# Second feed-forward product reworked to token-major Strassen with 512-wide outputs, residual kept in place, and the on-chip buffer pools re-divided

A Trainium2 kernel in Tile, reviewed for correctness before it was run.

## The reference

~~~python
import jax, jax.numpy as jnp
from jax import lax
import numpy as np
D_MODEL = 2048
BATCH = 1
SEQ = 512
DEPTH = 1
CHUNK = 64
Q_BLOCK = 128
SB_HEADS = 8
SB_HEAD_DIM = 128
SB_WIDTH = SB_HEADS * SB_HEAD_DIM
SGU_GROUPS = 8
SGU_GROUP_DIM = 128
SGU_WIDTH = SGU_GROUPS * SGU_GROUP_DIM
SGU_LEN = 128
D_FF = 4 * D_MODEL
IN_COLS = 3 * SB_WIDTH + 2 * SGU_WIDTH + 2 * D_MODEL
EPS = 1e-6
kernel_name = "hybrid_stickbreak_sgu_block"
def rms_norm(x, g):
    xf = x.astype(jnp.float32)
    y = xf * lax.rsqrt(jnp.mean(xf * xf, axis=-1, keepdims=True) + EPS)
    return (y * g.astype(jnp.float32)).astype(x.dtype)
def layer_norm(x, g, b):
    xf = x.astype(jnp.float32)
    mu = jnp.mean(xf, axis=-1, keepdims=True)
    xc = xf - mu
    y = xc * lax.rsqrt(jnp.mean(xc * xc, axis=-1, keepdims=True) + EPS)
    return (y * g.astype(jnp.float32) + b.astype(jnp.float32)).astype(x.dtype)
def stick_breaking_attention(q, k, v):
    seq = q.shape[2]
    scale = SB_HEAD_DIM ** -0.5
    outs = []
    for blk in range(seq // Q_BLOCK):
        q0 = blk * Q_BLOCK
        kend = q0 + Q_BLOCK
        qb = q[:, :, q0:kend].astype(jnp.float32)
        kb = k[:, :, :kend].astype(jnp.float32)
        vb = v[:, :, :kend]
        z = jnp.einsum('bhtd,bhsd->bhts', qb, kb) * scale
        t_idx = q0 + jnp.arange(Q_BLOCK)[:, None]
        s_idx = jnp.arange(kend)[None, :]
        past = s_idx < t_idx
        log_keep = jnp.where(past, jax.nn.log_sigmoid(-z), 0.0)
        tail = lax.cumsum(log_keep, axis=3, reverse=True) - log_keep
        log_a = jax.nn.log_sigmoid(z) + tail
        a = jnp.where(past, jnp.exp(log_a), 0.0)
        outs.append(jnp.einsum('bhts,bhsd->bhtd', a.astype(v.dtype), vb))
    return jnp.concatenate(outs, axis=2)
def spatial_gating(u, v, ln_g, ln_b, w_s, b_s):
    bsz, seq, _ = v.shape
    v = layer_norm(v, ln_g, ln_b)
    vc = v.reshape(bsz, seq // SGU_LEN, SGU_LEN, SGU_GROUPS, SGU_GROUP_DIM)
    pos = jnp.arange(SGU_LEN)
    mask = (pos[None, :] // CHUNK) <= (pos[:, None] // CHUNK)
    w = jnp.where(mask[None], w_s, jnp.zeros_like(w_s))
    mixed = jnp.einsum('gij,bcjgd->bcigd', w, vc) + b_s.T[:, :, None]
    return u * mixed.reshape(bsz, seq, SGU_WIDTH)
def setup_inputs(seed: int = 0) -> dict:
    key = jax.random.key(seed)
    ks = jax.random.split(key, 16)
    f32 = jnp.float32
    nrm = lambda k, shape, s: jax.random.normal(k, shape, f32) * s
    return {
        "x": nrm(ks[0], (BATCH, SEQ, D_MODEL), 1.0),
        "g_mix": 1.0 + nrm(ks[1], (DEPTH, D_MODEL), 0.05),
        "w_in": nrm(ks[2], (DEPTH, D_MODEL, IN_COLS), D_MODEL ** -0.5),
        "g_q": 1.0 + nrm(ks[3], (DEPTH, SB_HEADS, SB_HEAD_DIM), 0.05),
        "g_k": 1.0 + nrm(ks[4], (DEPTH, SB_HEADS, SB_HEAD_DIM), 0.05),
        "sgu_ln_g": 1.0 + nrm(ks[5], (DEPTH, SGU_WIDTH), 0.05),
        "sgu_ln_b": nrm(ks[6], (DEPTH, SGU_WIDTH), 0.02),
        "w_spatial": nrm(ks[7], (DEPTH, SGU_GROUPS, SGU_LEN, SGU_LEN), SGU_LEN ** -0.5),
        "b_spatial": 1.0 + nrm(ks[8], (DEPTH, SGU_GROUPS, SGU_LEN), 0.05),
        "w_oa": nrm(ks[9], (DEPTH, SB_WIDTH, D_MODEL), SB_WIDTH ** -0.5),
        "w_ob": nrm(ks[10], (DEPTH, SGU_WIDTH, D_MODEL), SGU_WIDTH ** -0.5),
        "w_out": nrm(ks[11], (DEPTH, D_MODEL, D_MODEL), D_MODEL ** -0.5),
        "g_ff": 1.0 + nrm(ks[12], (DEPTH, D_MODEL), 0.05),
        "w_ff1": nrm(ks[13], (DEPTH, D_MODEL, D_FF), D_MODEL ** -0.5),
        "w_ff2": nrm(ks[14], (DEPTH, D_FF, D_MODEL), D_FF ** -0.5),
    }
def reference(x, g_mix, w_in, g_q, g_k, sgu_ln_g, sgu_ln_b, w_spatial, b_spatial,
              w_oa, w_ob, w_out, g_ff, w_ff1, w_ff2):
    bsz, seq, _ = x.shape
    splits = [SB_WIDTH, 2 * SB_WIDTH, 3 * SB_WIDTH,
              3 * SB_WIDTH + SGU_WIDTH, 3 * SB_WIDTH + 2 * SGU_WIDTH,
              3 * SB_WIDTH + 2 * SGU_WIDTH + D_MODEL]
    for l in range(DEPTH):
        h = rms_norm(x, g_mix[l])
        proj = h @ w_in[l]
        q, k, v_sb, u, v_sg, gate_a, gate_b = jnp.split(proj, splits, axis=-1)
        q = rms_norm(q.reshape(bsz, seq, SB_HEADS, SB_HEAD_DIM), g_q[l])
        k = rms_norm(k.reshape(bsz, seq, SB_HEADS, SB_HEAD_DIM), g_k[l])
        v_sb = v_sb.reshape(bsz, seq, SB_HEADS, SB_HEAD_DIM)
        o = stick_breaking_attention(q.transpose(0, 2, 1, 3), k.transpose(0, 2, 1, 3),
                                     v_sb.transpose(0, 2, 1, 3))
        y_a = o.transpose(0, 2, 1, 3).reshape(bsz, seq, SB_WIDTH) @ w_oa[l]
        u = jax.nn.gelu(u, approximate=False)
        v_sg = jax.nn.gelu(v_sg, approximate=False)
        s = spatial_gating(u, v_sg, sgu_ln_g[l], sgu_ln_b[l], w_spatial[l], b_spatial[l])
        y_b = s @ w_ob[l]
        merged = jax.nn.sigmoid(gate_a) * y_a + jax.nn.sigmoid(gate_b) * y_b
        x = x + merged @ w_out[l]
        h2 = rms_norm(x, g_ff[l])
        x = x + jnp.square(jax.nn.relu(h2 @ w_ff1[l])) @ w_ff2[l]
    return x
_drawn_inputs = setup_inputs
def setup_inputs(seed=0):
    import zlib
    import numpy as np
    out = dict(_drawn_inputs(seed))
    spreads = {}
    factors = {'g_q': 7.947, 'g_k': 7.617, 'sgu_ln_g': 3.799, 'sgu_ln_b': 8.0, 'b_spatial': 3.626}
    for name, (base, spread) in spreads.items():
        noise = np.random.default_rng([zlib.crc32(name.encode()), seed]).standard_normal(out[name].shape)
        drawn = base * np.exp(spread * noise) if base else spread * noise
        out[name] = __import__('jax').numpy.asarray(drawn.astype(out[name].dtype))
    for name, factor in factors.items():
        out[name] = (out[name] * factor).astype(out[name].dtype)
    return out
~~~

## The kernel before

This version passed the check below.

~~~python
import collections
from contextlib import ExitStack
import concourse.bass as bass
import concourse.tile as tile
from concourse import mybir
from concourse.masks import make_identity
from concourse._compat import with_exitstack
F32 = mybir.dt.float32
F32R = mybir.dt.float32r
AF = mybir.ActivationFunctionType
ALU = mybir.AluOpType
AX = mybir.AxisListType
P = 128
D = 2048
S = 512
NTB = S // P
KT = D // P
HEADS = 8
SBW = 1024
SGW = 1024
GROUPS = 8
DFF = 4 * D
EPS = 1e-6
CK = 2
W = 512
@with_exitstack
def tile_hybrid_layer(ctx: ExitStack, tc: tile.TileContext, x, g_mix, w_in, g_q, g_k, ln_g, ln_b,
                      w_sp, b_sp, w_oa, w_ob, w_out, g_ff, w_ff1, w_ff2, out):
    nc = tc.nc
    const = ctx.enter_context(tc.tile_pool(name="const", bufs=1))
    wpool = ctx.enter_context(tc.tile_pool(name="wpool", bufs=3))
    small = ctx.enter_context(tc.tile_pool(name="small", bufs=8))
    slots = ctx.enter_context(tc.tile_pool(name="slots", bufs=81))
    ps_acc = ctx.enter_context(tc.tile_pool(name="ps_acc", bufs=5, space=bass.MemoryType.PSUM))
    ps_aux = ctx.enter_context(tc.tile_pool(name="ps_aux", bufs=3, space=bass.MemoryType.PSUM))
    def slot(name, dt=F32):
        return slots.tile([P, 512], dt, name=name, tag="slot")
    def acc(name):
        return ps_acc.tile([P, 512], F32, name=name, tag="acc")
    def aux(name):
        return ps_aux.tile([P, 512], F32, name=name, tag="aux")
    def tiny(n, name):
        return small.tile([P, n], F32, name=name, tag=f"tiny{n}")
    def f32(ap):
        return ap.bitcast(F32)
    def mm3(o, lh, rh, start, stop, **kw):
        nc.tensor.matmul(o, lhsT=lh[0], rhs=rh[0], start=start, stop=False, **kw)
        nc.tensor.matmul(o, lhsT=lh[0], rhs=rh[1], start=False, stop=False, **kw)
        nc.tensor.matmul(o, lhsT=lh[1], rhs=rh[0], start=False, stop=stop, **kw)
    state = {"load": None}
    behind = collections.deque()
    def step():
        if behind:
            behind.popleft()()
    def flush():
        while behind:
            step()
    def weight(wap, kt, c0, w=W):
        ck = CK * W // w
        raw = wpool.tile([P, ck, w], F32, name="w_raw", tag="w_raw", bufs=3)
        state["load"] = nc.sync.dma_start(
            out=raw, in_=wap[kt * P:(kt + ck) * P, c0:c0 + w].rearrange("(k p) c -> p k c", p=P))
        hi = wpool.tile([P, ck, w], F32R, name="w_hi", tag="w_piece", bufs=6)
        nc.scalar.copy(out=hi, in_=raw)
        lo = wpool.tile([P, ck, w], F32R, name="w_lo", tag="w_piece", bufs=6)
        nc.vector.tensor_tensor(out=lo, in0=raw, in1=f32(hi), op=ALU.subtract)
        return hi, lo
    def split(src, name, scale=None):
        hi, lo = slot(name + "_hi", F32R), slot(name + "_lo", F32R)
        split_to(hi, lo, src, scale)
        return hi, lo
    def split_to(hi, lo, src, scale=None):
        if scale is None:
            nc.scalar.copy(out=hi, in_=src)
            nc.vector.tensor_tensor(out=lo, in0=src, in1=f32(hi), op=ALU.subtract)
        else:
            nc.scalar.activation(out=hi, in_=src, func=AF.Copy, scale=scale)
            nc.vector.scalar_tensor_tensor(out=lo, in0=src, scalar=scale, in1=f32(hi),
                                           op0=ALU.mult, op1=ALU.subtract)
    early = []
    def by_token(wap, c0, lhs, nk, evac, name):
        o = [acc(name) for _ in range(NTB)]
        for kt in range(0, nk, CK):
            hi, lo = early.pop() if early else weight(wap, kt, c0)
            for tb in range(NTB):
                for k in range(CK):
                    a = [part[:, tb * P:(tb + 1) * P] for part in lhs(kt + k)]
                    mm3(o[tb], a, (hi[:, k, :], lo[:, k, :]), kt + k == 0, kt + k == nk - 1)
            step()
        for tb in range(NTB):
            evac(tb, o[tb])
    def by_column(wap, c0, rhs, nk, evac, name, w=W):
        o = [acc(name) for _ in range(w // P)]
        ck = CK * W // w
        for kt in range(0, nk, ck):
            hi, lo = weight(wap, kt, c0, w)
            for c in range(w // P):
                for k in range(ck):
                    a = [part[:, k, c * P:(c + 1) * P] for part in (hi, lo)]
                    mm3(o[c], a, rhs(kt + k), kt + k == 0, kt + k == nk - 1)
            for _ in range(ck // CK):
                step()
        for c in range(w // P):
            evac(c, o[c])
    def strassen(wap, r0, c0, rhs, evac):
        KH = 4
        half = []
        for h in range(2):
            raw = wpool.tile([P, KH, 2, P], F32, name="w_raw", tag="w_raw", bufs=3)
            state["load"] = nc.sync.dma_start(
                out=raw.rearrange("p k h c -> p k (h c)"),
                in_=wap[r0:r0 + 2 * KH * P, c0:c0 + 2 * P].rearrange("(k h p) c -> h p k c", p=P, h=2)[h])
            half.append(raw)
        w11, w21 = half[0][:, :, 0, :], half[0][:, :, 1, :]
        w12, w22 = half[1][:, :, 0, :], half[1][:, :, 1, :]
        sums = [wpool.tile([P, 2, KH, P], F32, name="w_sum", tag="w_piece", bufs=6) for _ in range(2)]
        sa, sc, sd, sb = sums[0][:, 0], sums[0][:, 1], sums[1][:, 0], sums[1][:, 1]
        for o, a, b in ((sa, w11, w21), (sc, sa, w22), (sd, sc, w12), (sb, w21, w22)):
            nc.gpsimd.tensor_tensor(out=o, in0=a, in1=b, op=ALU.add)
        banks = [acc("q") for _ in range(4)]
        for w, name, b, first, last in ((w11, "y11", 0, True, False), (w12, "y21", 1, True, True),
                                        (sa, "m7", 2, True, False), (sc, "m6", 0, False, False),
                                        (sd, "y22", 3, True, True), (w22, "m4", 2, False, True),
                                        (sb, "m5", 0, False, True)):
            both = wpool.tile([P, 2, KH, P], F32R, name="w_both", tag="w_piece", bufs=6)
            split_to(both[:, 0], both[:, 1], w)
            o = banks[b][:, :2 * P]
            for k in range(KH):
                mm3(o, (both[:, 0, k, :], both[:, 1, k, :]), rhs(k, name), first and k == 0, k == KH - 1,
                    skip_group_check=True)
            evac(name, o)
    warm = const.tile([P, 1], F32, name="warm")
    nc.gpsimd.memset(warm, 0.0)
    nc.scalar.activation(out=warm, in_=warm, func=AF.Sigmoid)
    ident = const.tile([P, P], F32, name="ident")
    make_identity(nc, ident)
    ones = const.tile([P, P], F32, name="ones")
    nc.gpsimd.memset(ones, 1.0)
    past = const.tile([P, P], F32, name="past")
    nc.gpsimd.memset(past, 1.0)
    nc.gpsimd.affine_select(out=past, in_=past, compare_op=ALU.is_gt, fill=0.0, base=0,
                            pattern=[[-1, P]], channel_multiplier=1)
    later = const.tile([P, P], F32, name="later")
    nc.gpsimd.memset(later, 0.0)
    nc.gpsimd.affine_select(out=later, in_=later, compare_op=ALU.is_gt,
                            fill=1.0, base=0, pattern=[[-1, P]], channel_multiplier=1)
    mhalf = const.tile([P, 4], F32, name="mhalf")
    nc.gpsimd.memset(mhalf, -0.5)
    def rsqrt(ms, n, name):
        r = tiny(n, name)
        nc.gpsimd.tensor_tensor(out=r, in0=ms, in1=mhalf[:, :n], op=ALU.pow)
        return r
    gm = const.tile([16, P], F32, name="gm")
    nc.sync.dma_start(out=gm, in_=g_mix.rearrange("o (k p) -> (o k) p", p=P))
    gains = const.tile([32, P], F32, name="gains")
    gT = const.tile([P, 16], F32, name="gT")
    gT2 = const.tile([P, 32], F32, name="gT2")
    def turn_gains(src, dst):
        n = src.shape[0]
        gp = aux("gp")
        nc.tensor.transpose(out=gp[:, :n], in_=src, identity=ident[:n, :n])
        nc.vector.tensor_copy(out=dst, in_=gp[:, :n])
    def load_gains():
        nc.sync.dma_start(out=gains[0:16, :], in_=g_ff.rearrange("o (k p) -> (o k) p", p=P))
        nc.sync.dma_start(out=gains[16:24, :], in_=g_q[0])
        nc.sync.dma_start(out=gains[24:32, :], in_=g_k[0])
    ss = const.tile([P, NTB, 7], F32, name="ss")
    rstd = const.tile([P, NTB], F32, name="rstd")
    rstd_b = const.tile([P, S], F32, name="rstd_b")
    xq = {}
    hT = []
    def load_xk(kt):
        t = slot("xk")
        nc.sync.dma_start(out=t.rearrange("p (b c) -> p b c", b=NTB),
                          in_=x[:, kt * P:(kt + 1) * P].rearrange("(b p) c -> p b c", p=P))
        for tb in range(NTB):
            xq[tb, kt] = t[:, tb * P:(tb + 1) * P]
        xq[kt] = t
    def load_x(q):
        for tb in range(NTB):
            t = slot("xq")
            nc.sync.dma_start(out=t, in_=x[tb * P:(tb + 1) * P, q * 512:(q + 1) * 512])
            for c in range(4):
                xq[tb, 4 * q + c] = t[:, c * P:(c + 1) * P]
            xq["r", tb, q] = t
    def squares(q):
        if q == 0:
            for kt in range(4):
                sq = slot("sq")
                nc.scalar.activation(out=sq, in_=xq[kt], func=AF.Square)
                nc.vector.tensor_reduce(out=ss[:, :, kt:kt + 1], in_=sq.rearrange("p (b c) -> p b c", b=NTB),
                                        axis=AX.X, op=ALU.add)
        else:
            for tb in range(NTB):
                sq = slot("sq")
                nc.scalar.activation(out=sq, in_=xq["r", tb, q], func=AF.Square,
                                     accum_out=ss[:, tb, 3 + q:4 + q])
    def hT_of(k):
        if k == len(hT):
            t = aux("xT")
            for tb in range(NTB):
                nc.tensor.transpose(out=t[:, tb * P:(tb + 1) * P], in_=xq[tb, k], identity=ident)
            hT.append(split(t, "hT", gT[:, k:k + 1]))
        return hT[k]
    def scale_of_x():
        ms = tiny(4, "ms")
        nc.vector.tensor_reduce(out=ms, in_=ss, axis=AX.X, op=ALU.add)
        nc.vector.tensor_scalar(out=ms, in0=ms, scalar1=1.0 / D, scalar2=EPS, op0=ALU.mult, op1=ALU.add)
        nc.gpsimd.tensor_tensor(out=rstd, in0=ms, in1=mhalf, op=ALU.pow)
    def along(r, r_b):
        rp = aux("rp")
        for tb in range(NTB):
            dg = slot("dg")
            nc.vector.tensor_scalar(out=dg[:, :P], in0=ident, scalar1=r[:, tb:tb + 1], scalar2=None,
                                    op0=ALU.mult)
            nc.tensor.matmul(rp[:, tb * P:(tb + 1) * P], lhsT=ones, rhs=dg[:, :P], start=True, stop=True)
        nc.vector.tensor_copy(out=r_b, in_=rp)
    load_xk(0)
    turn_gains(gm, gT)
    load_xk(1)
    early.append(weight(w_in[0], 0, 0))
    load_xk(2)
    load_xk(3)
    behind.extend([lambda: load_x(1), lambda: load_x(2), lambda: (load_x(3), squares(0), load_gains()),
                   lambda: squares(1), lambda: squares(2), lambda: squares(3), scale_of_x,
                   lambda: turn_gains(gains, gT2),
                   lambda: along(rstd, rstd_b)])
    win = w_in[0]
    oT = [None] * HEADS
    scale = float(P) ** -0.5
    def heads_of(c0, g0, half, name):
        n, parts = [], []
        def evac(tb, o):
            raw = slot(name + "_raw")
            nc.scalar.activation(out=raw, in_=o, func=AF.Copy, scale=rstd[:, tb:tb + 1])
            sq = slot("sq")
            nc.gpsimd.tensor_tensor(out=sq, in0=raw, in1=raw, op=ALU.mult)
            m = tiny(4, "m")
            nc.vector.tensor_reduce(out=m, in_=sq.rearrange("p (h d) -> p h d", d=P), axis=AX.X,
                                    op=ALU.add)
            nc.vector.tensor_scalar(out=m, in0=m, scalar1=1.0 / P, scalar2=EPS, op0=ALU.mult,
                                    op1=ALU.add)
            r = rsqrt(m, 4, "r")
            raw3 = raw.rearrange("p (h d) -> p h d", d=P)
            nc.vector.tensor_tensor(out=raw3, in0=raw3, in1=r.unsqueeze(2).to_broadcast([P, 4, P]),
                                    op=ALU.mult)
            n.append(raw)
        by_token(win, c0 + half * W, hT_of, KT, evac, name)
        def head(h):
            t = aux(name + "T")
            for tb in range(NTB):
                nc.tensor.transpose(out=t[:, tb * P:(tb + 1) * P], in_=n[tb][:, h * P:(h + 1) * P],
                                    identity=ident)
            g = g0 + half * 4 + h
            parts.append(split(t, name + "T", gT2[:, g:g + 1]))
        behind.extend([lambda h=h: head(h) for h in range(4)])
        return parts
    def attention(half, qT, kT, v):
        a, aT = {}, {}
        def weights(h):
            room = {0: ("a", 384), 1: ("b", 0), 2: ("a", 0), 3: ("c", 0)}
            beta = {k: slot("beta") for k in "abc"}
            for tb in (3, 2, 1, 0):
                n = (tb + 1) * P
                key, c = room[tb]
                z = aux("z")
                mm3(z[:, :n], [q[:, tb * P:n] for q in qT[h]], [k[:, :n] for k in kT[h]], True, True)
                b = beta[key][:, c:c + n]
                keep = slot("keep")
                nc.scalar.activation(out=keep[:, :n], in_=z[:, :n], func=AF.Sigmoid, scale=-scale)
                nc.scalar.activation(out=b, in_=z[:, :n], func=AF.Sigmoid, scale=scale)
                nc.vector.tensor_tensor(out=keep[:, n - P:n], in0=keep[:, n - P:n], in1=later, op=ALU.max)
                rest = slot("rest")
                nc.vector.tensor_tensor_scan(out=rest[:, :n][:, ::-1], data0=keep[:, :n][:, ::-1],
                                             data1=keep[:, :n][:, ::-1], initial=1.0,
                                             op0=ALU.mult, op1=ALU.min)
                nc.gpsimd.tensor_tensor(out=b[:, n - P:], in0=b[:, n - P:], in1=past, op=ALU.mult)
                nc.vector.tensor_tensor(out=b[:, :n - 1], in0=b[:, :n - 1], in1=rest[:, 1:n], op=ALU.mult)
                a[h, tb] = b
        def turn(h):
            hi = {k: slot("aT_hi", F32R) for k in "abc"}
            lo = {k: slot("aT_lo", F32R) for k in "abc"}
            for sb in range(NTB):
                t = aux("aT")
                for tb in range(sb, NTB):
                    nc.tensor.transpose(out=t[:, tb * P:(tb + 1) * P],
                                        in_=a[h, tb][:, sb * P:(sb + 1) * P], identity=ident)
                key, c = {0: ("a", 0), 1: ("b", 0), 2: ("c", 0), 3: ("b", 384)}[sb]
                n = S - sb * P
                parts = hi[key][:, c:c + n], lo[key][:, c:c + n]
                split_to(*parts, t[:, sb * P:])
                aT[h, sb] = parts
        def product(h):
            o = aux("o")
            for sb in range(NTB):
                mm3(o[:, sb * P:], [p[:, h * P:(h + 1) * P] for p in v[sb]], aT[h, sb],
                    sb == 0, sb == NTB - 1)
            oT[half * 4 + h] = split(o, "oT")
        steps = [[(weights, 0)], [], [(weights, 1)], [(turn, 0)], [(weights, 2)], [(product, 0), (turn, 1)], [(weights, 3)], [(product, 1), (turn, 2)], [], [(product, 2), (turn, 3)], [], [(product, 3)]]
        return [lambda fs=fs: [f(h) for f, h in fs] for fs in steps]
    for half in range(2):
        qT = heads_of(0, 16, half, "q")
        kT = heads_of(SBW, 24, half, "k")
        v = []
        by_token(win, 2 * SBW + half * W, hT_of, KT,
                 lambda tb, o, v=v: v.append(split(o, "v", rstd[:, tb:tb + 1])), "v")
        behind.extend(attention(half, qT, kT, v))
    def gate(c0, name):
        g = []
        def evac(c, o):
            s = slot(name)
            nc.vector.tensor_tensor(out=s, in0=o, in1=rstd_b, op=ALU.mult)
            nc.scalar.activation(out=s, in_=s, func=AF.Sigmoid)
            g.append(s)
        by_column(win, c0, hT_of, KT, evac, name)
        return g
    GA = 3 * SBW + 2 * SGW
    merged_a = []
    ga = [gate(GA, "ga"), gate(GA + W, "ga")]
    flush()
    for j in range(D // W):
        g = ga[j] if j < 2 else gate(GA + j * W, "ga")
        def evac_a(c, o):
            m = slot("merged_a")
            nc.vector.tensor_tensor(out=m, in0=o, in1=g[c], op=ALU.mult)
            merged_a.append(m)
        by_column(w_oa[0], j * W, lambda k: oT[k], SBW // P, evac_a, "ya")
    vg = {}
    VS = 3 * SBW + SGW
    for half in range(2):
        def evac_v(tb, o):
            t = slot("vg")
            nc.scalar.activation(out=t, in_=o, func=AF.Gelu, scale=rstd[:, tb:tb + 1])
            vg[tb, half] = t
        by_token(win, VS + half * W, hT_of, KT, evac_v, "vg")
    ref = state["load"]
    lng, lnb = [], []
    with tc.issue_after(ref.ins):
        for half in range(2):
            for src, dst, nm in ((ln_g, lng, "lng"), (ln_b, lnb, "lnb")):
                t = slot(nm)
                nc.sync.dma_start(out=t, in_=src[:, half * W:(half + 1) * W].to_broadcast([P, W]))
                dst.append(t)
    vn = {}
    def normed(tb):
        st = tiny(12, "st")
        for half in range(2):
            nc.vector.bn_stats(out=st[:, half * 6:half * 6 + 6], in_=vg[tb, half])
        mv = tiny(2, "mv")
        nc.vector.bn_aggr(out=mv, in_=st)
        ve = tiny(1, "ve")
        nc.vector.tensor_scalar(out=ve, in0=mv[:, 1:2], scalar1=EPS, scalar2=None, op0=ALU.add)
        r = rsqrt(ve, 1, "r")
        for half in range(2):
            t = vg[tb, half]
            y = slot("y")
            nc.vector.tensor_scalar(out=y, in0=t, scalar1=mv[:, 0:1], scalar2=r, op0=ALU.subtract,
                                    op1=ALU.mult)
            nc.gpsimd.tensor_tensor(out=y, in0=y, in1=lng[half], op=ALU.mult)
            nc.gpsimd.tensor_tensor(out=y, in0=y, in1=lnb[half], op=ALU.add)
            vn[tb, half] = split(y, "vn")
    behind.extend([lambda tb=tb: normed(tb) for tb in range(NTB)])
    u = []
    for half in range(2):
        def evac_u(c, o):
            t = slot("u")
            nc.vector.tensor_tensor(out=t, in0=o, in1=rstd_b, op=ALU.mult)
            nc.scalar.activation(out=t, in_=t, func=AF.Gelu)
            u.append(t)
        by_column(win, 3 * SBW + half * W, hT_of, KT, evac_u, "u")
    wsT = []
    with tc.issue_after(ref.ins):
        ws, bs = [], []
        for half in range(2):
            t = slot("ws")
            nc.sync.dma_start(out=t.rearrange("p (g j) -> p g j", g=4),
                              in_=w_sp[0, half * 4:half * 4 + 4].rearrange("g i j -> i g j"))
            ws.append(t)
            t = slot("bs")
            nc.sync.dma_start(out=t, in_=b_sp.rearrange("o g i -> o (g i)")[:, half * W:(half + 1) * W]
                              .to_broadcast([P, W]))
            bs.append(t)
    def spatial(half):
        t = aux("wsT")
        for g in range(4):
            nc.tensor.transpose(out=t[:, g * P:(g + 1) * P], in_=ws[half][:, g * P:(g + 1) * P],
                                identity=ident)
        m = slot("wsm")
        nc.vector.tensor_copy(out=m[:64, :], in_=t[:64, :])
        m3 = m.rearrange("p (g i) -> p g i", g=4)
        nc.vector.memset(m3[64:, :, :64], 0.0)
        nc.vector.tensor_copy(out=m3[64:, :, 64:],
                              in_=t.rearrange("p (g i) -> p g i", g=4)[64:, :, 64:])
        for i in range(2):
            pair = slot("wsp", F32R)
            p3 = pair.rearrange("p (g h i) -> p g h i", g=2, h=2)
            split_to(p3[:, :, 0, :], p3[:, :, 1, :], m3[:, 2 * i:2 * i + 2, :])
            wsT.append(pair)
    sT = []
    def mixed(g):
        half, c = g // 4, (g % 4) * P
        both = wsT[g // 2][:, (g % 2) * 2 * P:(g % 2 + 1) * 2 * P]
        t = slot("smix")
        for pair in range(2):
            o = aux("mix").rearrange("p (b h i) -> p b h i", b=2, h=2)
            for b in range(2):
                vh, vl = (p[:, c:c + P] for p in vn[pair * 2 + b, half])
                nc.tensor.matmul(o[:, b].rearrange("p h i -> p (h i)"), lhsT=vh, rhs=both, start=True,
                                 stop=False)
                nc.tensor.matmul(o[:, b, 1], lhsT=vl, rhs=both[:, :P], start=False, stop=True)
            t3 = t[:, pair * 2 * P:(pair + 1) * 2 * P].rearrange("p (b i) -> p b i", b=2)
            nc.vector.tensor_tensor(out=t3, in0=o[:, :, 1, :], in1=bs[half][:, c:c + P].unsqueeze(1)
                                    .to_broadcast([P, 2, P]), op=ALU.add)
            nc.vector.tensor_tensor(out=t3, in0=o[:, :, 0, :], in1=t3, op=ALU.add)
        nc.gpsimd.tensor_tensor(out=t, in0=t, in1=u[g], op=ALU.mult)
        sT.append(split(t, "sT"))
    flush()
    behind.extend([lambda: spatial(0), lambda: spatial(1)])
    behind.extend([lambda g=g: mixed(g) for g in range(GROUPS)])
    gb = [gate(GA + D, "gb"), gate(GA + D + W, "gb")]
    mT = []
    for j in range(D // W):
        g = gb.pop(0) if gb else gate(GA + D + j * W, "gb")
        flush()
        def evac_b(c, o):
            m = slot("merged")
            nc.vector.tensor_tensor(out=m, in0=o, in1=g[c], op=ALU.mult)
            nc.gpsimd.tensor_tensor(out=m, in0=m, in1=merged_a[j * 4 + c], op=ALU.add)
            mT.append(split(m, "mT"))
        by_column(w_ob[0], j * W, lambda k: sT[k], SGW // P, evac_b, "yb")
    x2 = {}
    x2T = []
    h2T = []
    ss2 = const.tile([P, NTB, 4], F32, name="ss2")
    for j in range(D // W):
        def evac_x(tb, o):
            t = x2[tb, j]
            nc.vector.tensor_tensor(out=t, in0=o, in1=t, op=ALU.add)
            sq = slot("sq")
            nc.scalar.activation(out=sq, in_=t, func=AF.Square, accum_out=ss2[:, tb, j:j + 1])
        ref = state["load"]
        with tc.issue_after(ref.ins):
            for tb in range(NTB):
                t = slot("x2")
                nc.sync.dma_start(out=t, in_=x[tb * P:(tb + 1) * P, j * W:(j + 1) * W])
                x2[tb, j] = t
        by_token(w_out[0], j * W, lambda k: mT[k], KT, evac_x, "xo")
        def turned(c, j=j):
            t = aux("x2T")
            for tb in range(NTB):
                nc.tensor.transpose(out=t[:, tb * P:(tb + 1) * P], in_=x2[tb, j][:, c * P:(c + 1) * P],
                                    identity=ident)
            k = j * 4 + c
            keep = slot("x2T")
            nc.scalar.copy(out=keep, in_=t)
            x2T.append(keep)
            h2T.append(split(t, "h2T", gT2[:, k:k + 1]))
        behind.extend([lambda c=c, turned=turned: turned(c) for c in range(4)])
    ms2 = tiny(4, "ms2")
    nc.vector.tensor_reduce(out=ms2, in_=ss2, axis=AX.X, op=ALU.add)
    nc.vector.tensor_scalar(out=ms2, in0=ms2, scalar1=1.0 / D, scalar2=EPS, op0=ALU.mult, op1=ALU.add)
    rstd2 = rsqrt(ms2, 4, "rstd2")
    behind.append(lambda: along(rstd2, rstd_b))
    HS = S // 2
    PAIRS = 4
    chunks = DFF // (PAIRS * 2 * P)
    def hidden(f, p):
        act = []
        def evac_f(c, o):
            t = slot("relu")
            nc.vector.scalar_tensor_tensor(out=t, in0=o, scalar=0.0, in1=rstd_b, op0=ALU.max, op1=ALU.mult)
            nc.scalar.activation(out=t, in_=t, func=AF.Square)
            act.append(t)
        by_column(w_ff1[0], (f * PAIRS + p) * 2 * P, lambda k: h2T[k], KT, evac_f, "f1", w=2 * P)
        return act
    def factors(act):
        y11, y12, y21, y22 = act[0][:, :HS], act[0][:, HS:], act[1][:, :HS], act[1][:, HS:]
        ta, tb = slot("m"), slot("m")
        m7, m6, m4, m5 = ta[:, :HS], ta[:, HS:], tb[:, :HS], tb[:, HS:]
        nc.gpsimd.tensor_tensor(out=m7, in0=y12, in1=y22, op=ALU.subtract)
        nc.gpsimd.tensor_tensor(out=m6, in0=m7, in1=y11, op=ALU.subtract)
        nc.gpsimd.tensor_tensor(out=m4, in0=y21, in1=m6, op=ALU.add)
        nc.gpsimd.tensor_tensor(out=m5, in0=y11, in1=y12, op=ALU.subtract)
        y = {}
        for name, src in (("y11", y11), ("y21", y21), ("m7", m7), ("m6", m6), ("y22", y22),
                          ("m4", m4), ("m5", m5)):
            t = slot("ys", F32R)
            y[name] = (t[:, :HS], t[:, HS:])
            split_to(*y[name], src)
        return y
    early = hidden(0, 0)
    for f in range(chunks):
        ys = [factors(early)]
        ys += [factors(hidden(f, p)) for p in range(1, PAIRS)]
        if f < chunks - 1:
            early = hidden(f + 1, 0)
        for j in range(D // (2 * P)):
            ca, cb = x2T[2 * j], x2T[2 * j + 1]
            a11, a12, a21, a22 = ca[:, :HS], ca[:, HS:], cb[:, :HS], cb[:, HS:]
            takes = {"y11": [(a11, ALU.add)], "y21": [(a11, ALU.add)], "m7": [(a22, ALU.add)],
                     "m6": [(a21, ALU.subtract)], "y22": [(a12, ALU.add)], "m4": [(a21, ALU.add)],
                     "m5": [(a22, ALU.subtract), (a12, ALU.add)]}
            def evac_y(name, o):
                for a, op in takes[name]:
                    nc.vector.tensor_tensor(out=a, in0=a, in1=o, op=op)
            strassen(w_ff2[0], f * PAIRS * 2 * P, j * 2 * P, lambda k, name: ys[k][name], evac_y)
            if f == chunks - 1:
                for pb in range(2):
                    t = aux("xo")
                    for b in range(2):
                        for c in range(2):
                            tb = pb * 2 + b
                            nc.tensor.transpose(out=t[:, (b * 2 + c) * P:(b * 2 + c + 1) * P],
                                                in_=(ca, cb)[c][:, tb * P:(tb + 1) * P], identity=ident)
                    r = slot("out")
                    nc.scalar.copy(out=r, in_=t)
                    nc.sync.dma_start(
                        out=out[pb * 2 * P:(pb + 1) * 2 * P, j * 2 * P:(j + 1) * 2 * P]
                        .rearrange("(b p) c -> p b c", p=P),
                        in_=r.rearrange("p (b c) -> p b c", b=2))
_INS = ["x", "g_mix", "w_in", "g_q", "g_k", "sgu_ln_g", "sgu_ln_b", "w_spatial", "b_spatial",
        "w_oa", "w_ob", "w_out", "g_ff", "w_ff1", "w_ff2"]
def kernel(**inputs):
    import numpy as np
    import concourse.bacc as bacc
    from concourse.bass_utils import run_bass_kernel_spmd as run
    nc = bacc.Bacc("TRN2", target_bir_lowering=False, num_devices=1)
    arrays, args = {}, {}
    for name in _INS:
        a = np.ascontiguousarray(inputs[name])
        arrays[f"in_{name}_dram"] = a
        args[name] = nc.dram_tensor(f"in_{name}_dram", a.shape, mybir.dt.from_np(a.dtype),
                                    kind="ExternalInput").ap()
    out = nc.dram_tensor("out_0_dram", (S, D), F32, kind="ExternalOutput").ap()
    args["x"] = args["x"][0]
    with tile.TileContext(nc, schedule_with_timeline_sim=True) as tc:
        tile_hybrid_layer(tc, *[args[n] for n in _INS], out)
    r = run(nc, [arrays], core_ids=[0])
    return r.results[0]["out_0_dram"].reshape(1, S, D)
~~~

## The change

The second feed-forward product now uses the activations as the stationary operand and streams 512 weight columns, so its output arrives token-major. It accumulates straight into the `x2` tiles, which removes the `x2T` copies and the final transposes. Each Strassen call covers 512 hidden rows by 1024 output columns, forms most weight sums in place, and takes its raw quarters from a new `whole` pool. That pool reuses the space of a `spare` pool, which earlier holds part of `hT` and the last four `mT` pairs.

~~~diff
--- before.py
+++ after.py
@@ -22,20 +22,24 @@
 DFF = 4 * D
 EPS = 1e-6
 CK = 2
 W = 512
+SLOTS = 72
+SPARE = 10
 @with_exitstack
 def tile_hybrid_layer(ctx: ExitStack, tc: tile.TileContext, x, g_mix, w_in, g_q, g_k, ln_g, ln_b,
                       w_sp, b_sp, w_oa, w_ob, w_out, g_ff, w_ff1, w_ff2, out):
     nc = tc.nc
     const = ctx.enter_context(tc.tile_pool(name="const", bufs=1))
     wpool = ctx.enter_context(tc.tile_pool(name="wpool", bufs=3))
     small = ctx.enter_context(tc.tile_pool(name="small", bufs=8))
-    slots = ctx.enter_context(tc.tile_pool(name="slots", bufs=81))
+    slots = ctx.enter_context(tc.tile_pool(name="slots", bufs=SLOTS))
+    before = ExitStack()
+    spare = before.enter_context(tc.tile_pool(name="spare", bufs=SPARE))
     ps_acc = ctx.enter_context(tc.tile_pool(name="ps_acc", bufs=5, space=bass.MemoryType.PSUM))
     ps_aux = ctx.enter_context(tc.tile_pool(name="ps_aux", bufs=3, space=bass.MemoryType.PSUM))
-    def slot(name, dt=F32):
-        return slots.tile([P, 512], dt, name=name, tag="slot")
+    def slot(name, dt=F32, pool=slots):
+        return pool.tile([P, 512], dt, name=name, tag="slot")
     def acc(name):
         return ps_acc.tile([P, 512], F32, name=name, tag="acc")
     def aux(name):
         return ps_aux.tile([P, 512], F32, name=name, tag="aux")
@@ -64,10 +68,10 @@
         nc.scalar.copy(out=hi, in_=raw)
         lo = wpool.tile([P, ck, w], F32R, name="w_lo", tag="w_piece", bufs=6)
         nc.vector.tensor_tensor(out=lo, in0=raw, in1=f32(hi), op=ALU.subtract)
         return hi, lo
-    def split(src, name, scale=None):
-        hi, lo = slot(name + "_hi", F32R), slot(name + "_lo", F32R)
+    def split(src, name, scale=None, pool=slots):
+        hi, lo = slot(name + "_hi", F32R, pool), slot(name + "_lo", F32R, pool)
         split_to(hi, lo, src, scale)
         return hi, lo
     def split_to(hi, lo, src, scale=None):
         if scale is None:
@@ -101,35 +105,45 @@
             for _ in range(ck // CK):
                 step()
         for c in range(w // P):
             evac(c, o[c])
-    def strassen(wap, r0, c0, rhs, evac):
-        KH = 4
-        half = []
-        for h in range(2):
-            raw = wpool.tile([P, KH, 2, P], F32, name="w_raw", tag="w_raw", bufs=3)
+    def strassen(wap, r0, c0, lhs, evac):
+        KH = 2
+        def piece(name):
+            return wpool.tile([P, KH, W], F32R, name=name, tag="w_piece", bufs=6)
+        def whole(name):
+            return state["whole"].tile([P, KH, W], F32, name=name, tag="whole")
+        def quarter(h, c):
+            raw = whole("w_raw")
             state["load"] = nc.sync.dma_start(
-                out=raw.rearrange("p k h c -> p k (h c)"),
-                in_=wap[r0:r0 + 2 * KH * P, c0:c0 + 2 * P].rearrange("(k h p) c -> h p k c", p=P, h=2)[h])
-            half.append(raw)
-        w11, w21 = half[0][:, :, 0, :], half[0][:, :, 1, :]
-        w12, w22 = half[1][:, :, 0, :], half[1][:, :, 1, :]
-        sums = [wpool.tile([P, 2, KH, P], F32, name="w_sum", tag="w_piece", bufs=6) for _ in range(2)]
-        sa, sc, sd, sb = sums[0][:, 0], sums[0][:, 1], sums[1][:, 0], sums[1][:, 1]
-        for o, a, b in ((sa, w11, w21), (sc, sa, w22), (sd, sc, w12), (sb, w21, w22)):
+                out=raw, in_=wap[r0:r0 + 2 * KH * P, c0 + c * W:c0 + (c + 1) * W]
+                .rearrange("(k h p) c -> h p k c", p=P, h=2)[h])
+            return raw
+        w11, w12, w21, w22 = quarter(0, 0), quarter(1, 0), quarter(0, 1), quarter(1, 1)
+        sc = whole("w_sum")
+        def plus(o, a, b):
             nc.gpsimd.tensor_tensor(out=o, in0=a, in1=b, op=ALU.add)
-        banks = [acc("q") for _ in range(4)]
-        for w, name, b, first, last in ((w11, "y11", 0, True, False), (w12, "y21", 1, True, True),
-                                        (sa, "m7", 2, True, False), (sc, "m6", 0, False, False),
-                                        (sd, "y22", 3, True, True), (w22, "m4", 2, False, True),
-                                        (sb, "m5", 0, False, True)):
-            both = wpool.tile([P, 2, KH, P], F32R, name="w_both", tag="w_piece", bufs=6)
-            split_to(both[:, 0], both[:, 1], w)
-            o = banks[b][:, :2 * P]
-            for k in range(KH):
-                mm3(o, (both[:, 0, k, :], both[:, 1, k, :]), rhs(k, name), first and k == 0, k == KH - 1,
-                    skip_group_check=True)
-            evac(name, o)
+        made = {"m7": lambda: plus(w11, w11, w21), "m6": lambda: plus(sc, w11, w22),
+                "y22": lambda: plus(w12, sc, w12), "m5": lambda: plus(w21, w21, w22)}
+        take = {"y11": w11, "y21": w12, "m7": w11, "m6": sc, "y22": w12, "m4": w22, "m5": w21}
+        banks = {}
+        for name, b, first, last in (("y11", 0, True, False), ("y21", 1, True, True),
+                                     ("m7", 2, True, False), ("m6", 0, False, False),
+                                     ("y22", 1, True, True), ("m4", 2, False, True),
+                                     ("m5", 0, False, True)):
+            if name in made:
+                made[name]()
+            hi, lo = piece("w_hi"), piece("w_lo")
+            split_to(hi, lo, take[name])
+            if first:
+                banks[b] = [(aux if b == 1 else acc)("q") for _ in range(2)]
+            for t in range(2):
+                o = banks[b][t]
+                for k in range(KH):
+                    y = [part[:, t * P:(t + 1) * P] for part in lhs(k, name)]
+                    mm3(o, y, (hi[:, k, :], lo[:, k, :]), first and k == 0, k == KH - 1,
+                        skip_group_check=True)
+                evac(name, t, o)
     warm = const.tile([P, 1], F32, name="warm")
     nc.gpsimd.memset(warm, 0.0)
     nc.scalar.activation(out=warm, in_=warm, func=AF.Sigmoid)
     ident = const.tile([P, P], F32, name="ident")
@@ -199,9 +213,9 @@
         if k == len(hT):
             t = aux("xT")
             for tb in range(NTB):
                 nc.tensor.transpose(out=t[:, tb * P:(tb + 1) * P], in_=xq[tb, k], identity=ident)
-            hT.append(split(t, "hT", gT[:, k:k + 1]))
+            hT.append(split(t, "hT", gT[:, k:k + 1], spare if k < SPARE // 2 else slots))
         return hT[k]
     def scale_of_x():
         ms = tiny(4, "ms")
         nc.vector.tensor_reduce(out=ms, in_=ss, axis=AX.X, op=ALU.add)
@@ -425,12 +439,11 @@
         def evac_b(c, o):
             m = slot("merged")
             nc.vector.tensor_tensor(out=m, in0=o, in1=g[c], op=ALU.mult)
             nc.gpsimd.tensor_tensor(out=m, in0=m, in1=merged_a[j * 4 + c], op=ALU.add)
-            mT.append(split(m, "mT"))
+            mT.append(split(m, "mT", pool=spare if len(mT) >= KT - 4 else slots))
         by_column(w_ob[0], j * W, lambda k: sT[k], SGW // P, evac_b, "yb")
     x2 = {}
-    x2T = []
     h2T = []
     ss2 = const.tile([P, NTB, 4], F32, name="ss2")
     for j in range(D // W):
         def evac_x(tb, o):
@@ -450,20 +463,19 @@
             for tb in range(NTB):
                 nc.tensor.transpose(out=t[:, tb * P:(tb + 1) * P], in_=x2[tb, j][:, c * P:(c + 1) * P],
                                     identity=ident)
             k = j * 4 + c
-            keep = slot("x2T")
-            nc.scalar.copy(out=keep, in_=t)
-            x2T.append(keep)
             h2T.append(split(t, "h2T", gT2[:, k:k + 1]))
         behind.extend([lambda c=c, turned=turned: turned(c) for c in range(4)])
     ms2 = tiny(4, "ms2")
     nc.vector.tensor_reduce(out=ms2, in_=ss2, axis=AX.X, op=ALU.add)
     nc.vector.tensor_scalar(out=ms2, in0=ms2, scalar1=1.0 / D, scalar2=EPS, op0=ALU.mult, op1=ALU.add)
     rstd2 = rsqrt(ms2, 4, "rstd2")
     behind.append(lambda: along(rstd2, rstd_b))
+    before.close()
+    state["whole"] = ctx.enter_context(tc.tile_pool(name="whole", bufs=5))
     HS = S // 2
-    PAIRS = 4
+    PAIRS = 2
     chunks = DFF // (PAIRS * 2 * P)
     def hidden(f, p):
         act = []
         def evac_f(c, o):
@@ -487,38 +499,27 @@
             t = slot("ys", F32R)
             y[name] = (t[:, :HS], t[:, HS:])
             split_to(*y[name], src)
         return y
-    early = hidden(0, 0)
+    takes = {"y11": [(0, 0, ALU.add)], "y21": [(0, 0, ALU.add)], "m7": [(1, 1, ALU.add)],
+             "m6": [(0, 1, ALU.subtract)], "y22": [(1, 0, ALU.add)], "m4": [(0, 1, ALU.add)],
+             "m5": [(1, 1, ALU.subtract), (1, 0, ALU.add)]}
+    ahead = [hidden(0, p) for p in range(PAIRS)]
     for f in range(chunks):
-        ys = [factors(early)]
-        ys += [factors(hidden(f, p)) for p in range(1, PAIRS)]
-        if f < chunks - 1:
-            early = hidden(f + 1, 0)
-        for j in range(D // (2 * P)):
-            ca, cb = x2T[2 * j], x2T[2 * j + 1]
-            a11, a12, a21, a22 = ca[:, :HS], ca[:, HS:], cb[:, :HS], cb[:, HS:]
-            takes = {"y11": [(a11, ALU.add)], "y21": [(a11, ALU.add)], "m7": [(a22, ALU.add)],
-                     "m6": [(a21, ALU.subtract)], "y22": [(a12, ALU.add)], "m4": [(a21, ALU.add)],
-                     "m5": [(a22, ALU.subtract), (a12, ALU.add)]}
-            def evac_y(name, o):
-                for a, op in takes[name]:
+        ys = [factors(act) for act in ahead]
+        ahead = []
+        for g in range(2):
+            if f < chunks - 1:
+                ahead.append(hidden(f + 1, g))
+            def evac_y(name, t, o):
+                for half, c, op in takes[name]:
+                    a = x2[2 * half + t, 2 * g + c]
                     nc.vector.tensor_tensor(out=a, in0=a, in1=o, op=op)
-            strassen(w_ff2[0], f * PAIRS * 2 * P, j * 2 * P, lambda k, name: ys[k][name], evac_y)
-            if f == chunks - 1:
-                for pb in range(2):
-                    t = aux("xo")
-                    for b in range(2):
-                        for c in range(2):
-                            tb = pb * 2 + b
-                            nc.tensor.transpose(out=t[:, (b * 2 + c) * P:(b * 2 + c + 1) * P],
-                                                in_=(ca, cb)[c][:, tb * P:(tb + 1) * P], identity=ident)
-                    r = slot("out")
-                    nc.scalar.copy(out=r, in_=t)
-                    nc.sync.dma_start(
-                        out=out[pb * 2 * P:(pb + 1) * 2 * P, j * 2 * P:(j + 1) * 2 * P]
-                        .rearrange("(b p) c -> p b c", p=P),
-                        in_=r.rearrange("p (b c) -> p b c", b=2))
+                    if f == chunks - 1 and (name, half, c) in (("m4", 0, 1), ("y21", 0, 0),
+                                                              ("m5", 1, 1), ("m5", 1, 0)):
+                        tb, j = 2 * half + t, 2 * g + c
+                        nc.sync.dma_start(out=out[tb * P:(tb + 1) * P, j * W:(j + 1) * W], in_=a)
+            strassen(w_ff2[0], f * PAIRS * 2 * P, g * 2 * W, lambda k, name: ys[k][name], evac_y)
 _INS = ["x", "g_mix", "w_in", "g_q", "g_k", "sgu_ln_g", "sgu_ln_b", "w_spatial", "b_spatial",
         "w_oa", "w_ob", "w_out", "g_ff", "w_ff1", "w_ff2"]
 def kernel(**inputs):
     import numpy as np
~~~

## The check

The check is the build for the chip, then a run in the instruction-level simulator with its race detector on. The run must end, and the outputs must be finite and agree with the reference within bounds. The ways it can end:

A. it passes
B. a data race: two accesses to the same memory (SBUF, PSUM or DRAM) that nothing orders, a PSUM bank conflict among them
C. a semaphore race: a wait that different increments can meet, or an increment or clear that is not ordered with a wait and can change what the wait sees
D. deadlock or hang: instructions wait on each other for ever, whether the build finds the cycle, the simulator stops, or the run times out
E. NaN or inf turns up in an output or on the way
F. wrong values: finite, but they differ from the reference by more than the check allows
G. a read of memory that was never written or still holds another tile's data, or an access out of bounds
H. the build refuses the kernel: no space, an operand or instruction that the hardware rules do not allow, or a check of the builder such as low-precision accumulation
I. the chip stops the program with an error

## The review, before the run

**SBUF space.** This place deserves the least trust.
- `slots` is 72 × 2 KiB, `spare` is 10 × 2 KiB and `wpool` is (3 + 6) × 4 KiB, which is 204800 bytes per partition.
- With 32-byte padding the constants add about 5600 bytes and `small` about 1280, giving roughly 211680.
- The Trainium skill's SBUF page gives 224 KiB less a 16 KiB scratch, or about 208 KiB. A little over 1 KiB remains, and the old version used 2 KiB less.
- `whole` is 5 × 4 KiB = 20 KiB, exactly the size of `spare`, so the later phase needs no more.

**Pool order.** `before.close()` runs while `ps_acc` and `ps_aux`, opened later, are still open. Those are PSUM pools, and `spare` is the last SBUF pool opened, so it is on top for its space. A builder demanding one global closing order would refuse this.

**Lifetime of `spare`.**
- `hT[0..4]` takes all 10 buffers.
- Their last reader is `gate(GA + D + j * W, "gb")` at j=3, which precedes the `evac_b` that sends `mT[12..15]` (8 tiles) there.
- The last `mT` reader is `by_token(w_out[0], ...)` at j=3, before the close.
- The closures still in `behind` are four `turned` and one `along`, and they use only `slots`. The release of `spare` tiles orders the first `whole` loads.

**Slots, 72.**
- While `hT` lives, other tiles have 72 − 22 = 50 buffers, against 81 − 32 = 49 before.
- At the last `gb` gate: 22 + 16 `sT` + 4 `merged_a` + 24 `mT` + 4 gates = 70.
- At `w_out` j=3: 24 `mT` + 16 `x2` + 24 `h2T` + 1 `sq` = 65.
- In the feed-forward, 16 `x2` + 32 `h2T` = 48. The second `factors` call adds 2 activations, 7 + 7 `ys` and 2 `m`, making 66.
- The next chunk's `ys` may wait for the previous 14, whose readers come earlier in code. No slot cycle appears.

**`whole`, 5 buffers.** Four quarters and `sc` are live together at `plus(sc, w11, w22)`. All are dead before the next call needs its fifth. `w_piece` needs 2 of its 6 per product.

**PSUM.** Banks 0 and 2 take 4 of 5 `acc` tiles. `y21` and `y22` each take 2 of 3 `aux` tiles, and `y22` starts afresh after the `y21` evacuation. Each output fills its own 512-column bank, so a start flag clears no other group. `m6` and `m5` add onto bank 0, and `m4` adds onto bank 2, without a start, as before. Reads between accumulations are ordered by dependencies on the same tile.

**In-place sums.**
- `y11` splits `w11` before `m7` overwrites it with w11+w21.
- `sc` then reads that sum plus `w22`.
- `y21` splits `w12` before `y22` makes sc+w12.
- `m4` uses untouched `w22`, and `m5` makes w21+w22 last.

These match the former `sa`, `sc`, `sd` and `sb`.

**Algebra and indices.** `quarter(h, c)` selects row block 2k+h and 512 columns c. Two k blocks × two h × 128 gives 512 rows, equal to `PAIRS * 2 * P`, with 16 chunks. `takes` keys (half, c) map the old a11, a21, a12, a22 to (0,0), (0,1), (1,0), (1,1). Expanding the seven products gives w11·y11+w12·y21 and its three counterparts correctly. `x2[2 * half + t, 2 * g + c]` matches both token and column ranges.

**Stores.** The last updates are `y21` for (0,0), `m4` for (0,1), and `m5` for (1,1) and (1,0). These are exactly the stored cases, and 16 tiles cover the output. No tile changes after its store is issued.

**Deferred work.** `hidden(0, 0)` steps twice per four k-tiles. `h2T[12..15]` therefore exist before kt=12, and `rstd_b` is rewritten before `evac_f`. All transposes of `x2` precede its feed-forward updates.

**Operands and numerics.** Both matmul operands are F32R pieces in the shapes `by_token` already uses. Each evacuation has one PSUM input. The three-term split is unchanged. Shorter chunks add only fp32 rounding. `whole`, `ys` and the banks are fully written before reading.

Chances: A 0.77, B 0.03, C 0.01, D 0.04, E 0.01, F 0.03, G 0.02, H 0.08, I 0.01.

Forecast: A

## The result

The version passed the check. It also gave the right result on a Trainium2 chip.

## An earlier try

An earlier version of this change deadlocked:

~~~text
DeadlockException: Deadlock detected!
Tile ws_5584 (needed by I-5585, InstDMACopy from kernel.py::386) is waiting for a slot of tag 'slot' of pool 'slots' (bufs=72); all of that tag's slots are held by hT_hi_127, hT_hi_139, hT_hi_183, hT_hi_195, hT_hi_239, hT_hi_251, hT_hi_310, hT_hi_322, hT_hi_366, hT_hi_378, hT_hi_422, hT_hi_434, hT_hi_478, hT_hi_490, hT_hi_530, hT_hi_542, hT_lo_128, hT_lo_140, hT_lo_184, hT_lo_196, hT_lo_240, hT_lo_252, hT_lo_311, hT_lo_323, hT_lo_367, hT_lo_379, hT_lo_423, hT_lo_435, hT_lo_479, hT_lo_491, hT_lo_531, hT_lo_543, merged_a_3544, merged_a_3546, merged_a_3548, merged_a_3550, merged_a_3676, merged_a_ [cut]
Tile w_hi_6134 (needed by I-6135, InstTensorCopy from kernel.py::66) is waiting for a slot of tag 'w_piece' of pool 'wpool' (bufs=6); all of that tag's slots are held by w_hi_6004, w_hi_6054, w_hi_6104, w_lo_6006, w_lo_6056, w_lo_6106.
Tile gb_5999 (needed by I-6014, InstMatmult from kernel.py::49) is waiting for a slot of tag 'acc' of pool 'ps_acc' (bufs=5); all of that tag's slots are held by gb_5592, gb_5593, gb_5594, gb_5595, gb_5998.
[cut]
~~~

From that version to this one:

~~~diff
--- before.py
+++ after.py
@@ -23,8 +23,8 @@
 EPS = 1e-6
 CK = 2
 W = 512
-RAWS = 8
 SLOTS = 72
+SPARE = 10
 @with_exitstack
 def tile_hybrid_layer(ctx: ExitStack, tc: tile.TileContext, x, g_mix, w_in, g_q, g_k, ln_g, ln_b,
                       w_sp, b_sp, w_oa, w_ob, w_out, g_ff, w_ff1, w_ff2, out):
@@ -33,10 +33,12 @@
     wpool = ctx.enter_context(tc.tile_pool(name="wpool", bufs=3))
     small = ctx.enter_context(tc.tile_pool(name="small", bufs=8))
     slots = ctx.enter_context(tc.tile_pool(name="slots", bufs=SLOTS))
+    before = ExitStack()
+    spare = before.enter_context(tc.tile_pool(name="spare", bufs=SPARE))
     ps_acc = ctx.enter_context(tc.tile_pool(name="ps_acc", bufs=5, space=bass.MemoryType.PSUM))
     ps_aux = ctx.enter_context(tc.tile_pool(name="ps_aux", bufs=3, space=bass.MemoryType.PSUM))
-    def slot(name, dt=F32):
-        return slots.tile([P, 512], dt, name=name, tag="slot")
+    def slot(name, dt=F32, pool=slots):
+        return pool.tile([P, 512], dt, name=name, tag="slot")
     def acc(name):
         return ps_acc.tile([P, 512], F32, name=name, tag="acc")
     def aux(name):
@@ -59,7 +61,7 @@
             step()
     def weight(wap, kt, c0, w=W):
         ck = CK * W // w
-        raw = wpool.tile([P, ck, w], F32, name="w_raw", tag="w_raw", bufs=RAWS)
+        raw = wpool.tile([P, ck, w], F32, name="w_raw", tag="w_raw", bufs=3)
         state["load"] = nc.sync.dma_start(
             out=raw, in_=wap[kt * P:(kt + ck) * P, c0:c0 + w].rearrange("(k p) c -> p k c", p=P))
         hi = wpool.tile([P, ck, w], F32R, name="w_hi", tag="w_piece", bufs=6)
@@ -67,8 +69,8 @@
         lo = wpool.tile([P, ck, w], F32R, name="w_lo", tag="w_piece", bufs=6)
         nc.vector.tensor_tensor(out=lo, in0=raw, in1=f32(hi), op=ALU.subtract)
         return hi, lo
-    def split(src, name, scale=None):
-        hi, lo = slot(name + "_hi", F32R), slot(name + "_lo", F32R)
+    def split(src, name, scale=None, pool=slots):
+        hi, lo = slot(name + "_hi", F32R, pool), slot(name + "_lo", F32R, pool)
         split_to(hi, lo, src, scale)
         return hi, lo
     def split_to(hi, lo, src, scale=None):
@@ -106,16 +108,18 @@
             evac(c, o[c])
     def strassen(wap, r0, c0, lhs, evac):
         KH = 2
-        def piece(name, dt=F32R, tag="w_piece", bufs=6):
-            return wpool.tile([P, KH, W], dt, name=name, tag=tag, bufs=bufs)
+        def piece(name):
+            return wpool.tile([P, KH, W], F32R, name=name, tag="w_piece", bufs=6)
+        def whole(name):
+            return state["whole"].tile([P, KH, W], F32, name=name, tag="whole")
         def quarter(h, c):
-            raw = piece("w_raw", F32, "w_raw", RAWS)
+            raw = whole("w_raw")
             state["load"] = nc.sync.dma_start(
                 out=raw, in_=wap[r0:r0 + 2 * KH * P, c0 + c * W:c0 + (c + 1) * W]
                 .rearrange("(k h p) c -> h p k c", p=P, h=2)[h])
             return raw
         w11, w12, w21, w22 = quarter(0, 0), quarter(1, 0), quarter(0, 1), quarter(1, 1)
-        sc = piece("w_sum", F32, "w_raw", RAWS)
+        sc = whole("w_sum")
         def plus(o, a, b):
             nc.gpsimd.tensor_tensor(out=o, in0=a, in1=b, op=ALU.add)
         made = {"m7": lambda: plus(w11, w11, w21), "m6": lambda: plus(sc, w11, w22),
@@ -210,7 +214,7 @@
             t = aux("xT")
             for tb in range(NTB):
                 nc.tensor.transpose(out=t[:, tb * P:(tb + 1) * P], in_=xq[tb, k], identity=ident)
-            hT.append(split(t, "hT", gT[:, k:k + 1]))
+            hT.append(split(t, "hT", gT[:, k:k + 1], spare if k < SPARE // 2 else slots))
         return hT[k]
     def scale_of_x():
         ms = tiny(4, "ms")
@@ -436,7 +440,7 @@
             m = slot("merged")
             nc.vector.tensor_tensor(out=m, in0=o, in1=g[c], op=ALU.mult)
             nc.gpsimd.tensor_tensor(out=m, in0=m, in1=merged_a[j * 4 + c], op=ALU.add)
-            mT.append(split(m, "mT"))
+            mT.append(split(m, "mT", pool=spare if len(mT) >= KT - 4 else slots))
         by_column(w_ob[0], j * W, lambda k: sT[k], SGW // P, evac_b, "yb")
     x2 = {}
     h2T = []
@@ -467,6 +471,8 @@
     nc.vector.tensor_scalar(out=ms2, in0=ms2, scalar1=1.0 / D, scalar2=EPS, op0=ALU.mult, op1=ALU.add)
     rstd2 = rsqrt(ms2, 4, "rstd2")
     behind.append(lambda: along(rstd2, rstd_b))
+    before.close()
+    state["whole"] = ctx.enter_context(tc.tile_pool(name="whole", bufs=5))
     HS = S // 2
     PAIRS = 2
     chunks = DFF // (PAIRS * 2 * P)
~~~

## Which parts matter

Each of these was run through the same check:

- the change without its part at lines 105 to 131 (from `def strassen(wap, r0, c0, rhs, evac):`) of the kernel before: was refused by the build ("IndexError: list index out of range /   line 528, in kernel: tile_hybrid_layer(tc, *[args[n] for n in _INS], out) /   line 511, in tile_hybrid_layer: strassen(w_ff2[0], f * PAIRS * 2 * P, g * 2 * W, lambda k, name: ys[k][name], evac_y)")

## Why

**The slot budget, where an earlier try failed.** That try kept `SLOTS = 72`, used eight `w_raw` buffers and put all of `hT` in `slots`.

Its build stopped on a `ws` tile with all 72 buffers held. The printed holders include all 32 `hT` tiles and the first `merged_a` tiles. The list is cut. The code supplies the rest by count: 32 `hT`, 16 `merged_a`, 16 `vn` and 8 `u` make exactly 72.

All of these are written earlier in code than `t = slot("ws")`. What would free them comes later:
- `hT` is last read by the `gb` gates.
- `merged_a` is last read in `evac_b`, which needs `sT`.
- `vn` and `u` are read in `mixed`, which needs `wsT`, and so `ws`.

A `gb` gate also cannot evacuate, because its `slot(name)` comes after `ws` in the same tag. The message agrees: four `gb` banks and a fifth fill `acc`, and the next matmul and weight piece wait behind them.

**What this version does.** `spare if k < SPARE // 2 else slots` moves ten `hT` tiles out, so the sum before `ws` is 62. Two `ws`, two `bs`, `wsm` and `wsp` follow, and 68 are held once both `spatial` calls are done. Counted in code order, `mixed(2)` peaks at 71; `mixed(1)` reaches 70, since its matmuls are the last readers of `wsT[0]`. The `u[g]` read by the in-place multiply frees its buffer before `split` asks for two. One buffer is left. By the same count, `SPARE = 8` would need 73 there (not run).

**`spare` used twice.** `mT[12..15]` needs eight of the ten buffers. The last `hT` reader is the fourth `gb` gate, earlier in code than the fourth `evac_b`. Starting at `KT - 6` would put twelve tiles, all live through the `w_out` product, into ten buffers: a deadlock by reading (not run).

**`spare` and `whole`.** Each is 20 KiB. With `slots` and `wpool`, either one makes 200 KiB, and both would make 220 KiB. The usable size is about 208 KiB by the SBUF page of the Trainium skill, so the accepted build implies shared space. The builder also took `before.close()` with two PSUM pools opened later still open. The race detector reported nothing between the last `mT` reads and the first `whole` loads.

**Chunk size.** `KH = 2` in `strassen` and `PAIRS = 2` must agree. The run with the old `strassen` kept its `KH = 4`, asked `ys[k][name]` for a third entry of a two-entry list, and got the printed IndexError.

**In-place weight sums.** `y11` splits `w11` before `m7` overwrites it. `y21` splits `w12` before `y22` does. `sc` reads the new `w11`. Tile dependencies keep each overwrite behind its earlier readers. Putting `m7` before `y11` would give finite wrong values (not run).

**PSUM.** Each `q` tile fills its own bank. `m6`, `m4` and `m5` continue without a start flag on tiles still held, and each `evac` read is ordered with the next matmul through the tile. `y22` has `first` set and takes new `aux` tiles.

**Residual in `x2`.** The last four `turned` closures run after the first two weight groups of `hidden(0, 0)`, before any `evac_y` changes `x2`. Each store is issued at the last update of its tile.

**Not settled.** No run isolates the `mT` share of `spare`, the `aux` choice for bank 1 or the store conditions. The exact bytes left in SBUF are not printed.

## On a chip

A simulator pass leaves open whether silicon keeps each partial sum when `m6`, `m4` and `m5` accumulate after a read, with bits that outlive a stop flag. The PSUM page of the Trainium skill says a synchronised read inside a group is allowed and that the last-matmul flag changes nothing. The stated result adds that this version was right on a Trainium2 chip; nothing shown gives its speed.

## The review in hindsight

The forecast was right. The deciding step was the comparison "other tiles have 72 − 22 = 50 buffers, against 81 − 32 = 49 before". The code that allocates `slot` while `hT` is live did not otherwise change before the feed-forward phase, so, once all of `hT` is written, one extra buffer means that code has no less room than in the old version. The earlier try had only 40 there and deadlocked.

The absolute counts have a real gap. They list 70 at the last `gb` gate, 65 at `w_out` and 66 in the feed-forward, but skip `spatial` and `mixed`. That phase is the tightest in code order, at 71 of 72, and the one where the earlier try stopped. "No slot cycle appears" therefore rested on the comparison alone there. Listing what is live at `t = slot("ws")`, which is 22 `hT`, 16 `merged_a`, 16 `vn` and 8 `u`, and following the count through `mixed` would have shown it.

The review gave least trust to SBUF space and treated pool closing order as a possible refusal. Both doubts were fair from the code, and the build closed both. Its account of the in-place sums, the chunk size and the bank reuse agrees with the result.

## What to carry to other kernels

When a pool is cut to make room for another, list every live tile at each phase, and look hardest where long-lived results pile up before their consumer's inputs are loaded. A tile that waits while every buffer of its tag is held by tiles whose last readers need that tile, directly or through another wait, is a deadlock. When buffers are lent to a second use, check that the first use's last reader comes earlier in code and that the second use's simultaneous tiles fit. A chunk size that appears both in a helper and in its caller must change in both.
